# A change to a kernel

A Trainium2 kernel in Tile. Each change is traced through the code before it is run; then its result is given, and at the end why.

## The inputs

From the reference program:

~~~python
D_MODEL = 1024
BATCH = 1
SEQ = 128
DEPTH = 2
DEC_BATCH = 1
DEC_SEQ = 512
PAST_LEN = 128
GRID_W = 64
N_EVEN = (DEPTH + 1) // 2
N_ODD = DEPTH // 2
N_SUB = 3
HEAD_DIM = 64
N_RET = 8
RET_DK = 64
RET_DV = 64
RET_CHUNK = 128
RET_GN_EPS = 1e-5
N_Q = 8
N_KV = 2
Q_GROUP = N_Q // N_KV
Q_BLOCK = 128
ROPE_THETA = 10000.0
N_NA = 16
NA_KR_MAX = 8
NA_KC = 16
D_FF = 2816
EPS = 1e-6
RET_W = N_RET * RET_DK
RET_VW = N_RET * RET_DV
GQA_W = N_Q * HEAD_DIM
KV_W = N_KV * HEAD_DIM
AB_IN = 2 * RET_W + 2 * RET_VW + GQA_W + 2 * KV_W
AB_SPLITS = (RET_W, 2 * RET_W, 2 * RET_W + RET_VW, 2 * RET_W + 2 * RET_VW,
             2 * RET_W + 2 * RET_VW + GQA_W, 2 * RET_W + 2 * RET_VW + GQA_W + KV_W)
AB_OUT = RET_VW + GQA_W
NA_W = N_NA * HEAD_DIM
kernel_name = 'hybrid_flow_retention_gqa_natten'
_drawn_inputs = setup_inputs
def setup_inputs(seed: int = 0) -> dict:
    key = jax.random.key(seed)
    ks = jax.random.split(key, 26)
    def nrm(i, shape, scale):
        return jax.random.normal(ks[i], shape, jnp.float32) * scale
    D = D_MODEL
    decay_logit = jnp.log(2.0 ** (5.0 + jnp.arange(N_RET, dtype=jnp.float32)) - 1.0)
    return {
        'x_prompt': nrm(0, (BATCH, SEQ, D), 1.0),
        'x_sample': nrm(1, (DEC_BATCH, DEC_SEQ, D), 1.0),
        'cache_gqa_k': nrm(2, (DEC_BATCH, N_EVEN, PAST_LEN, N_KV, HEAD_DIM), 1.0),
        'cache_gqa_v': nrm(3, (DEC_BATCH, N_EVEN, PAST_LEN, N_KV, HEAD_DIM), 1.0),
        'state_ret_fwd': nrm(4, (DEC_BATCH, N_EVEN, N_RET, RET_DK, RET_DV), 0.5),
        'state_ret_bwd': nrm(5, (DEC_BATCH, N_EVEN, N_RET, RET_DK, RET_DV), 0.5),
        'cache_na_k': nrm(6, (DEC_BATCH, N_ODD, PAST_LEN, N_NA, HEAD_DIM), 1.0),
        'cache_na_v': nrm(7, (DEC_BATCH, N_ODD, PAST_LEN, N_NA, HEAD_DIM), 1.0),
        'c': nrm(8, (DEC_BATCH, D), 1.0),
        'c_ctx': nrm(9, (D,), 1.0),
        'mod_w': nrm(10, (DEPTH, D, 3 * N_SUB * D), 0.5 * D ** -0.5),
        'mod_b': nrm(11, (DEPTH, 3 * N_SUB * D), 0.02),
        'norm_pre': 1.0 + nrm(12, (DEPTH, N_SUB, D), 0.02),
        'norm_post': 1.0 + nrm(13, (DEPTH, N_SUB, D), 0.02),
        'ffn_w_in': nrm(14, (DEPTH, 2, D, 2 * D_FF), D ** -0.5),
        'ffn_w_out': nrm(15, (DEPTH, 2, D_FF, D), D_FF ** -0.5),
        'ab_w_in': nrm(16, (N_EVEN, D, AB_IN), D ** -0.5),
        'ab_w_out': nrm(17, (N_EVEN, AB_OUT, D), AB_OUT ** -0.5),
        'ret_decay_fwd': decay_logit[None, :] + nrm(18, (N_EVEN, N_RET), 0.1),
        'ret_decay_bwd': decay_logit[None, :] + nrm(19, (N_EVEN, N_RET), 0.1),
        'ret_gn': 1.0 + nrm(20, (N_EVEN, RET_VW), 0.02),
        'gqa_q_norm': 1.0 + nrm(21, (N_EVEN, HEAD_DIM), 0.02),
        'gqa_k_norm': 1.0 + nrm(22, (N_EVEN, HEAD_DIM), 0.02),
        'na_w_qkv': nrm(23, (N_ODD, D, 3 * NA_W), D ** -0.5),
        'na_w_out': nrm(24, (N_ODD, NA_W, D), NA_W ** -0.5),
        'na_rpb': nrm(25, (N_ODD, N_NA, 2 * NA_KR_MAX - 1, 2 * NA_KC - 1), 0.1),
    }
def setup_inputs(seed=0):
    import zlib
    import numpy as np
    out = dict(_drawn_inputs(seed))
    spreads = {}
    factors = {'cache_gqa_k': 5.477,
     'cache_gqa_v': 4.189,
     'norm_post': 5.704,
     'ret_gn': 8.0,
     'gqa_q_norm': 8.0,
     'gqa_k_norm': 3.494,
     'na_rpb': 5.276}
    for name, (base, spread) in spreads.items():
        noise = np.random.default_rng([zlib.crc32(name.encode()), seed]).standard_normal(out[name].shape)
        drawn = base * np.exp(spread * noise) if base else spread * noise
        out[name] = __import__('jax').numpy.asarray(drawn.astype(out[name].dtype))
    for name, factor in factors.items():
        out[name] = (out[name] * factor).astype(out[name].dtype)
    return out
~~~

## The kernel

This version passes the check below. Parts that the changes do not touch are left out, as marked.

~~~python
import itertools
from contextlib import ExitStack
import concourse.bass as bass
import concourse.tile as tile
from concourse import mybir
from concourse._compat import with_exitstack
F32 = mybir.dt.float32
F32R = mybir.dt.float32r
BF16 = mybir.dt.bfloat16
AF = mybir.ActivationFunctionType
ALU = mybir.AluOpType
AX = mybir.AxisListType
D = 1024
NK = D // 128
NT = 5
TOK = NT * 128
SAMPLE, PROMPT = 0, 1
D_FF = 2816
N_FF = D_FF // 128
PARTS = (2, 4, 4, 4, 4, 4)
EPS = 1e-6
W_BUFS = 5
# ... lines 23 to 28 stand in the diff
        self.nc, self.raw_pool, self.w_pool, self.specs = nc, raw_pool, w_pool, specs
        self.raws, self.ready = [], []
        self.n_dma = self.n_split = self.n_get = self.n_done = 0
        self.late, self.extra = late, {}
        self.limit = W_BUFS
    def load(self):
        if self.n_dma == len(self.specs):
            return
        k, n, srcs = self.specs[self.n_dma][1]
        raw = self.raw_pool.tile([128, 1024], F32, tag="raw", name="raw", bufs=RAW_BUFS)
        view = raw[:, :k * n].rearrange("p (k n) -> p k n", k=k)
        for p0, np_, c0, src in srcs:
            self.nc.sync.dma_start(out=view[p0:p0 + np_, :, c0:c0 + src.shape[-1]], in_=src)
        self.raws.append(raw)
        self.n_dma += 1
    def _room(self):
# ... lines 45 to 47 left out
        if key in self.late:
            return key in self.extra
        held = [k for k, _ in self.specs[self.n_done:self.n_split] if k not in self.late]
        return len(held) < self.limit
    def pump(self):
        while self.n_dma < min(len(self.specs), self.n_split + RAW_BUFS):
            self.load()
        while self._room():
            self.split()
            self.load()
    def split(self):
        key, (k, n, _) = self.specs[self.n_split]
        raw = self.raws.pop(0)
        if key in self.late:
            hi, lo = self.extra.pop(key)()
        else:
            hi = self.w_pool.tile([128, 1024], F32R, tag="whi", name="whi", bufs=W_BUFS)
            lo = self.w_pool.tile([128, 1024], F32R, tag="wlo", name="wlo", bufs=W_BUFS)
        self.nc.scalar.copy(hi[:, :k * n], raw[:, :k * n])
        self.nc.vector.tensor_tensor(
            out=lo[:, :k * n], in0=raw[:, :k * n], in1=hi[:, :k * n].bitcast(F32), op=ALU.subtract
        )
        self.ready.append(
            (hi[:, :k * n].rearrange("p (k n) -> p k n", k=k), lo[:, :k * n].rearrange("p (k n) -> p k n", k=k))
        )
        self.n_split += 1
    def get(self, key):
        assert self.specs[self.n_get][0] == key, (self.specs[self.n_get][0], key)
        self.n_get += 1
        return self.ready.pop(0)
# ... lines 78 to 80 left out
PASSES = ((0, 0), (0, 1), (1, 0))
GROUPS = ((0, 384), (384, 256))
def whole(src):
    return src.shape[1], src.shape[2], [(0, 128, 0, src)]
def kblock(w, k0, nk, c0, n):
    return w[k0 * 128:(k0 + nk) * 128, c0:c0 + n].rearrange("(k p) n -> p k n", p=128)
def merge(a, b, idle=None):
    ta, tb = sum(c for c, _ in a), sum(c for c, _ in b)
    qa, qb = [g for _, g in a], [g for _, g in b]
    da = db = 0.0
    while qa or qb:
        use_a = qa and (not qb or da * tb <= db * ta)
        q = qa if use_a else qb
        cost = next(q[0], None)
        if idle and not qa:
            idle()
        if cost is None:
            q.pop(0)
        elif use_a:
            da += cost
        else:
            db += cost
@with_exitstack
def hybrid_flow_kernel(ctx: ExitStack, tc: tile.TileContext, I, O, subs=None):
    nc = tc.nc
    subs = subs or [(l, s) for l in range(2) for s in range(3)]
    const = ctx.enter_context(tc.tile_pool(name="const", bufs=1))
    state = ctx.enter_context(tc.tile_pool(name="state", bufs=1))
    dram = ctx.enter_context(tc.tile_pool(name="dram", bufs=1, space=bass.MemoryType.DRAM))
    wpool = ctx.enter_context(tc.tile_pool(name="w", bufs=1))
    tokp = ctx.enter_context(tc.tile_pool(name="tok", bufs=2))
    small = ctx.enter_context(tc.tile_pool(name="small", bufs=4))
    cur = {}
    def bank(shape=(128, 512), dtype=F32):
        return cur["ps"].tile(list(shape), dtype, tag="ps", name="ps")
    def psum_pool():
        return tc.tile_pool(name="psum", bufs=8, space=bass.MemoryType.PSUM, reuse_waits="tile")
    def big(tag, shape, dtype=F32):
        return tokp.tile(list(shape), dtype, tag=tag, name=tag)
    specs = []
    def ffn_parts():
        f0, out = 0, []
        for n in PARTS:
            out.append(list(range(f0, f0 + n)))
            f0 += n
        return out
    late = set()
    def ffn_specs(l, j):
        wi, wo = I["ffn_w_in"][l, j], I["ffn_w_out"][l, j]
        first = not specs
        if first:
            for q in range(NK // 2):
                srcs = [(0, 128, 256 * u, kblock(wi, 2 * q, 2, u * D_FF, 256)) for u in range(2)]
                specs.append((("first", q), (2, 512, srcs)))
        for p, fts in enumerate(ffn_parts()):
            for f in fts if p or not first else ():
                for u in range(2):
                    specs.append((("in", l, j, f, u), whole(kblock(wi, 0, 8, u * D_FF + f * 128, 128))))
            if p < len(PARTS) - 1:
                for h in range(2):
                    for f in fts[::2]:
                        specs.append((("out", l, j, f, h), whole(kblock(wo, f, 2, h * 512, 512))))
            else:
                for f in fts:
                    specs.append((("out", l, j, f), whole(kblock(wo, f, 1, 0, 1024))))
                late.update(("out", l, j, f) for f in fts[-2:])
    AB_COLS = {"q": 0, "k": 512, "v": 1024, "g": 1536}
    def ab_specs():
        w, wo = I["ab_w_in"][0], I["ab_w_out"][0]
        for j in range(5):
            if j < 4:
                for n in "qkvg":
                    specs.append((("ab", n, j), whole(kblock(w, 0, 8, AB_COLS[n] + 128 * j, 128))))
            if j > 0:
                for n in GQA_BESIDE[j - 1]:
                    c0 = {"k": 2560, "v": 2688}.get(n)
                    specs.append((("gqa", n), whole(kblock(w, 0, 8, 2048 + 128 * n if c0 is None else c0, 128))))
        for k in (0, 2):
            for h in range(2):
                specs.append((("mo", 0, k, h), whole(kblock(wo, k, 2, h * 512, 512))))
        for j in (0, 2):
            for h in range(2):
                srcs = []
                for g in range(2):
                    r0 = 512 + 256 * g + 64 * j
                    src = wo[r0:r0 + 128, h * 512:(h + 1) * 512].rearrange("(k p) n -> p k n", p=64)
                    srcs.append((64 * g, 64, 0, src))
                specs.append((("mo", 0, 4 + j, h), (2, 512, srcs)))
        late.update(("mo", 0, k, h) for k, h in OUT_LATE)
    def na_specs():
        w, wo = I["na_w_qkv"][0], I["na_w_out"][0]
        for j in range(8):
            for n in range(3):
                specs.append((("na", n, j), whole(kblock(w, 0, 8, 1024 * n + 128 * j, 128))))
        for k in range(0, NK, 2):
            for h in range(2):
                specs.append((("mo", 1, k, h), whole(kblock(wo, k, 2, h * 512, 512))))
        late.update(("mo", 1, k, h) for k, h in OUT_LATE)
# ... lines 179 to 183 left out
    ident = const.tile([128, 128], F32, name="ident")
# ... lines 185 to 199 left out
    hT = [state.tile([128, NK, TOK], F32R, name=f"hT{i}") for i in range(2)]
    modrows = [[dram.tile([2, D], F32, name=f"mod{l}_{r}") for r in range(9)] for l in range(2)]
    nc.scalar.activation(out=cc, in_=craw, func=AF.Silu)
    def split(src, hi, lo):
        a = nc.scalar.copy(hi, src)
        return a, nc.vector.tensor_tensor(out=lo, in0=src, in1=hi.bitcast(F32), op=ALU.subtract)
# ... lines 206 to 210 left out
    def mod_gen(pool, todo):
        N, NQ = 512, 4
        units = [(l, r, h, q) for l, r in todo for h in range(D // N) for q in range(NQ)]
        raws, late = {}, []
        def load(i):
            if i < len(units):
                l, r, h, q = units[i]
                raw = pool.tile([128, 2, N], F32, tag="mraw", name="mraw", bufs=2)
# ... lines 219 to 221 left out
        for i, (l, r, h, q) in enumerate(units):
            load(i + 1)
            raw = raws.pop(i)
# ... lines 225 to 238 left out
            if q == NQ - 1:
                row = pool.tile([128, 256], F32, tag="mrow1", name="mrow1", bufs=2)
                c0 = r * D + h * N
# ... lines 242 to 248 left out
                def reduce(acc=acc, l=l, r=r, h=h, row=row):
# ... lines 250 to 258 left out
                    for c in range(2):
                        dst = modrows[l][r][c, h * N:(h + 1) * N].rearrange("(e n) -> e n", e=2)
# ... lines 261 to 295 left out
        for m, (src, c0, n) in zip(ms, pieces):
# ... lines 297 to 305 left out
    def post_norm(t, pieces, G, last=False):
        yg = big("tok", [128, D])
        r = rstd(pieces)
        for i, (src, c0, n) in enumerate(pieces):
            eng = nc.vector if src.space == bass.MemoryType.PSUM or (last and i) else nc.gpsimd
            eng.tensor_tensor(out=yg[:, c0:c0 + n], in0=src, in1=G[cond_of(t)][:, c0:c0 + n], op=ALU.mult)
        for c0, n in [(c0, n) for _, c0, n in pieces] if last else [(0, D)]:
# ... lines 313 to 321 left out
        ps = [bank([128, 4, 128]) for _ in range(2)]
# ... lines 323 to 338 left out
    def tail(emit, pieces, G, nxt, m, mid=None):
# ... lines 340 to 348 left out
        def turn(t):
            if nxt is not None:
                return to_feature(t, xn[t], m)
# ... lines 352 to 366 left out
    def finish(t):
        dst = O["y_sample"][0, t * 128:(t + 1) * 128, :] if t < 4 else O["y_prompt"][0]
# ... lines 369 to 391 left out
    def ffn(fp, l, s, pending, side, nxt, banks0=None):
# ... lines 393 to 395 left out
        G = m = None
# ... lines 397 to 412 left out
        for p, fts in enumerate(parts):
# ... lines 414 to 459 left out
            if p == 2:
                G = load_gate(l, s, 0.5)
# ... lines 462 to 472 left out
            if not last:
                for h in range(2):
                    ws = [stream.get(("out", l, j, f, h)) for f in fts[::2]]
                    for tiles in ((0, 1, 2), (3, 4)):
# ... lines 477 to 483 left out
                        for t in tiles:
                            dst = yacc[t][:, h * 512:(h + 1) * 512]
# ... lines 486 to 489 left out
            else:
# ... lines 491 to 504 left out
                def emit(t):
                    acc = [bank() for _ in range(2)]
                    cols = [slice(h * 512, (h + 1) * 512) for h in range(2)]
# ... lines 508 to 517 left out
                    for h in range(2):
                        dst = yacc[t][:, cols[h]]
# ... lines 520 to 525 left out
    def start(sp, l, s):
# ... lines 527 to 534 left out
        def load(ct):
            for kk in range(2):
                raw = raws[ct, kk] = sp.tile([128, 4, 2, 128], F32, tag="raw", name="raw", bufs=8)
# ... lines 538 to 553 left out
        for t in range(NT):
            xn = pre_norm(t)
            for half in range(2):
                ps = bank([128, 4, 128])
                for k in range(4):
                    c0 = (4 * half + k) * 128
# ... lines 560 to 659 left out
    def evac(banks, dst, scale=None):
# ... lines 661 to 665 left out
    def evac_f32(banks, dst, func=AF.Copy):
        for grp, (o, n) in enumerate(GROUPS):
            nc.scalar.activation(out=dst[:, o:o + n], in_=banks[grp], func=func)
    def mixer_ab(mp, mctx, pending, nxt):
        rctx, gctx = ExitStack(), ExitStack()
        rp = rctx.enter_context(tc.tile_pool(name="ret", bufs=1, reuse_waits="tile"))
        xctx = ExitStack()
        xp = xctx.enter_context(tc.tile_pool(name="retx", bufs=1, side="right", reuse_waits="tile"))
        def mt(shape=(128, TOK), dtype=F32):
            return mp.tile(list(shape), dtype, tag="m", name="m", bufs=10)
        def rt(shape=(128, TOK), dtype=F32):
            return rp.tile(list(shape), dtype, tag="r", name="r", bufs=6)
        def wt(tag, shape, dtype=F32):
            return wpool.tile(list(shape), dtype, tag=tag, name=tag, bufs=W_BUFS)
# ... lines 680 to 715 left out
        jobs, after = [], []
# ... lines 717 to 725 left out
        def project(j, banks=None):
            out = {}
            def steps():
                bs = banks
                for half, names in enumerate(("qk", "vg")):
# ... lines 731 to 736 left out
                    if half == 0:
# ... lines 738 to 740 left out
                        kp = out["kp"] = rp.tile([128, 128], F32, tag="kp", name="kp", bufs=2)
# ... lines 742 to 759 left out
        def retain(j, pr):
            def scores(hh, jt):
                qk, r = pr["qk"], slice(64 * hh, 64 * hh + 64)
                ps = bank()
                for n, (a, b) in enumerate(PASSES):
                    nc.tensor.matmul(
                        out=ps, lhsT=qk[r, 2 + a, jt * 128:(jt + 1) * 128], rhs=qk[r, b, 0:512],
                        start=(n == 0), stop=(n == 2),
                    )
                st = wt("wlo", [128, 512])
                nc.vector.tensor_tensor(
                    out=st, in0=ps, in1=tab[hh][:, 384 - 128 * jt:896 - 128 * jt], op=ALU.mult
                )
                S = wt("whi", [128, 2, 512], F32R)
                split(st, S[:, 0, :], S[:, 1, :])
                return S
# ... lines 776 to 801 left out
            def steps():
# ... lines 803 to 806 left out
                v2 = big("tok", [128, NT, 2, 128], F32R)
                pa, pb = bank([128, 4, 128]), bank([128, 1, 128])
# ... lines 809 to 819 left out
                items = [(hh, jt) for hh in range(2) for jt in range(4)]
# ... lines 821 to 833 left out
                nc.tensor.transpose(pk, pr["kp"], ident)
# ... lines 835 to 895 left out
        def group_norm(j, o, gate):
# ... lines 897 to 911 left out
            def back():
                pa, pb = spare_bank([128, 4, 128]), spare_bank([128, 128])
# ... lines 914 to 924 left out
        def token_major(gT):
            pa, pb = bank([128, 4, 128]), bank([128, 128])
# ... lines 927 to 929 left out
        def heads_in(n, gT):
# ... lines 931 to 934 left out
            def turn():
                pa, pb = token_major(gT)
                nc.scalar.copy(gt[:, 0:4].rearrange("p t h d -> p (t h d)"), pa)
                nc.scalar.copy(gt[:, 4].rearrange("p h d -> p (h d)"), pb)
# ... lines 939 to 952 left out
            def rope():
                t2 = tmp[:, 1, 0:512].rearrange("p (t h d) -> p t h d", t=4, h=2)
                for hh in range(2):
                    src = gt[:, 0:4, hh, :].rearrange("p t (a b e) -> p t a b e", a=2, b=2)
                    dst = t2[:, :, hh, :].rearrange("p t (a b e) -> p t a b e", a=2, b=2)
# ... lines 958 to 964 left out
            return [turn, norm, wait, scale, rope]
        def values_in(vT):
            def load():
                nc.sync.dma_start(out=v[:, 5, :], in_=I["cache_gqa_v"][0, 0].rearrange("s h d -> s (h d)"))
            def turn():
                pa, pb = token_major(vT)
                nc.scalar.copy(v[:, 0:4, :], pa)
                nc.scalar.copy(v[:, 4, :], pb)
                nc.sync.dma_start(out=O["new_gqa_v"][0, 0].rearrange("s h d -> s (h d)"), in_=v[:, 4, :])
            return [load, turn]
        def keys_in(gt):
            cache = mt([128, 1, 2, 64])
# ... lines 977 to 991 left out
            def turn(key, part, h, last):
                blk = st[key, part].rearrange("p b u d -> p b (u d)")
                n = blk.shape[1] // 2
                for i in range(0, n, 4):
                    m = min(4, n - i)
                    ps = bank([128, 4, 128], F32R)
                    for t in range(m):
                        nc.tensor.transpose(ps[:, t, :], blk[:, 2 * (i + t) + h, :], ident_r)
                    src = ps[:, 0:m, :].rearrange("p t d -> p (t d)").bitcast(F32)
                    if key == "c":
                        dst = kT2[:, part, h, 512:640]
                    elif i == 4:
                        dst = kPT[:, part, h, :]
                    else:
                        dst = kT2[:, part, h, 0:512]
                    if h:
                        nc.vector.tensor_copy(dst, src)
                    else:
                        nc.scalar.copy(dst, src)
                if last:
                    st.pop((key, part))
# ... lines 1013 to 1021 left out
        def queries_in(j):
# ... lines 1023 to 1027 left out
            def turn(hh):
                if hh == 0 and j % 2 == 0:
                    for i in range(2):
                        qT[2 * j + i] = mt(dtype=F32R)
                ps = spare_bank([128, 4, 128], F32R)
                for t in range(4):
                    nc.tensor.transpose(ps[:, t, :], stk[:, t, hh, :], ident_r)
                dst, src = qT[2 * j + hh][:, 0:512], ps.rearrange("p t d -> p (t d)").bitcast(F32)
                if hh:
                    nc.vector.tensor_copy(dst, src)
                else:
                    nc.scalar.copy(dst, src)
# ... lines 1040 to 1066 left out
        pr, gen = project(0, banks)
# ... lines 1068 to 1074 left out
        for j in range(4):
# ... lines 1076 to 1084 left out
            if j < 3:
                nx, gen = project(j + 1)
                beside.insert(0, (26100, gen))
            merge(beside, [(22000, retain(j, pr))], job)
            pr = nx
# ... lines 1090 to 1092 left out
        gp = gctx.enter_context(tc.tile_pool(name="gqa", bufs=1, reuse_waits="tile"))
# ... lines 1094 to 1101 left out
        with tc.tile_pool(name="psa", bufs=2, space=bass.MemoryType.PSUM, reuse_waits="tile") as pp:
            def pt_bank(shape=(128, 4, 128), dtype=F32):
                return pp.tile(list(shape), dtype, tag="pt", name="pt", bufs=3)
            spare_bank = pt_bank
            ptag = [0]
            def pt_tile():
                ptag[0] ^= 1
                return big(("tok", "xn")[ptag[0]], [128, 512])
            def scores(h, t, total):
                ps = pp.tile([128, 2, 512], F32, tag="sc", name="sc", bufs=2)
                q = qT[h][:, t * 128:(t + 1) * 128]
                for c in range(2):
                    for p in range(2):
                        nc.tensor.matmul(
                            out=ps[:, c, 0:320], lhsT=q, rhs=kT2[:, p, h // 4, c * 320:(c + 1) * 320],
                            start=(p == 0), stop=(p == 1),
                        )
                nb = small.tile([128, 1], F32, tag="nb", name="nb")
                nc.vector.tensor_reduce(out=nb, in_=ps[:, :, 0:320], axis=AX.XY, op=ALU.max)
                nc.vector.tensor_scalar(out=nb, in0=nb, scalar1=-0.125, scalar2=None, op0=ALU.mult)
                n = next(count) % 10
                P = gp.tile([128, 2, 320], F32, tag="P", name="P", bufs=6) if n < 6 else mt([128, 2, 320])
                nc.scalar.activation(out=P, in_=ps[:, :, 0:320], func=AF.Exp, scale=0.125, bias=nb, accum_out=total)
                return P.rearrange("p a b -> p (a b)")
            def turn(Ps, kt):
                ps = pt_bank()
                for i in range(4):
                    nc.tensor.transpose(ps[:, i, :], Ps[i][:, kt * 128:(kt + 1) * 128], ident)
                PT = pt_tile()
                if kt % 2:
                    nc.scalar.copy(PT, ps.rearrange("p i q -> p (i q)"))
                else:
                    nc.vector.tensor_copy(PT, ps.rearrange("p i q -> p (i q)"))
                return PT
            def weigh(acc, PT, kt):
                for g in range(2):
                    nc.tensor.matmul(
                        out=acc[64 * g:64 * g + 64, :], lhsT=v[:, kt if kt < 4 else 5, 64 * g:64 * g + 64],
                        rhs=PT[:, 256 * g:256 * g + 256], start=(kt == 0), stop=(kt == 4),
                    )
            def prompt():
                Ps = []
                for g in range(2):
                    ps = pp.tile([128, 4, 128], F32, tag="sc", name="sc", bufs=2)
# ... lines 1146 to 1153 left out
                    P = mt([128, 4, 128])
                    nc.vector.tensor_reduce(out=nb, in_=ps, axis=AX.X, op=ALU.max)
                    nc.vector.tensor_scalar(out=nb, in0=nb, scalar1=-0.125, scalar2=None, op0=ALU.mult)
                    for i in range(4):
                        nc.scalar.activation(
                            out=P[:, i, :], in_=ps[:, i, :], func=AF.Exp, scale=0.125, bias=nb[:, i], accum_out=sm[:, i]
                        )
                    nc.vector.reciprocal(out=sm, in_=sm)
                    nc.vector.tensor_tensor(out=P, in0=P, in1=sm.to_broadcast([128, 4, 128]), op=ALU.mult)
                    Ps.append(P)
                yield
                PT = []
                for g in range(2):
                    ps = pt_bank()
                    for i in range(4):
                        nc.tensor.transpose(ps[:, i, :], Ps[g][:, i, :], ident)
                    PT.append(pt_tile())
                    (nc.vector.tensor_copy if g else nc.scalar.copy)(PT[g], ps.rearrange("p i q -> p (i q)"))
                yield
                acc = pp.tile([128, 512], F32, tag="av", name="av", bufs=1)
                for g in range(2):
                    nc.tensor.matmul(
                        out=acc[64 * g:64 * g + 64, :], lhsT=v[:, 4, 64 * g:64 * g + 64], rhs=PT[g],
# ... lines 1177 to 1179 left out
                split(acc, hT[0][:, 4:8, 512:640], hT[1][:, 4:8, 512:640])
                yield
            units = [(h, q) for h in range(4) for q in range(2)]
            items = [(h + 4 * g, 2 * q + i) for h, q in units for g in range(2) for i in range(2)]
            side, Ps, sums, count = prompt(), [], {}, itertools.count()
            def more():
                n = len(Ps)
                if n < len(items):
                    if n % 4 == 0:
                        sums[n // 4] = small.tile([128, 4, 1], F32, tag="sums", name="sums", bufs=3)
                    Ps.append(scores(*items[n], sums[n // 4][:, n % 4]))
            for _ in range(4 + AHEAD):
                more()
            for n, (h, q) in enumerate(units):
                sm = sums.pop(n)
                nc.vector.reciprocal(out=sm, in_=sm)
                diag = wt("wlo", [128, 4, 128])
                nc.gpsimd.tensor_tensor(
                    out=diag, in0=ident.unsqueeze(1).to_broadcast([128, 4, 128]), in1=sm.to_broadcast([128, 4, 128]),
                    op=ALU.mult,
                )
                acc = pp.tile([128, 2, 256], F32, tag="av", name="av", bufs=1)
# ... lines 1202 to 1206 left out
                for kt in range(5):
                    PT = turn(Ps[4 * n:4 * n + 4], kt)
                    if kt:
                        weigh(acc[:, 0], late, kt - 1)
# ... lines 1211 to 1213 left out
                    late = PT
                weigh(acc[:, 0], late, 4)
                rs = wt("whi", [128, 2, 256])
                nc.scalar.copy(rs[:, 0], acc[:, 1])
                nc.vector.tensor_tensor(out=rs[:, 1], in0=acc[:, 0], in1=rs[:, 0], op=ALU.mult)
                split(rs[:, 1], *(hT[i][:, 4 + h, 256 * q:256 * q + 256] for i in range(2)))
                if n >= 4:
                    next(side, None)
                if n == 5:
                    G = load_gate(0, 1, 1.0)
        open_psum()
        stream.limit = W_BUFS
        gctx.close()
        wo = mctx.enter_context(tc.tile_pool(name="wo0", bufs=1, reuse_waits="tile"))
        return out_proj(0, wo, G, nxt, m)
    rel = dram.tile([16, 128, 384], F32, name="rel")
    def spread_bias(after):
# ... lines 1231 to 1233 left out
        zero = big("tok", [1, PAD])
# ... lines 1235 to 1238 left out
        nc.gpsimd.dma_start(out=flat[:, PAD + 16 * 465:], in_=zero)
        nc.gpsimd.dma_start(
            out=flat[:, PAD:PAD + 16 * 465], in_=I["na_rpb"][0].rearrange("h a b -> (h a b)").unsqueeze(0)
        )
        ap = flat[0:1, :]
        for c in range(16):
            nc.gpsimd.dma_start(
                out=rows[c], in_=bass.AP(ap.tensor, ap.offset + PAD - 1 - c, [[31, 240], [1, 48]])
            )
        by_head = rows.rearrange("c (h u) d -> h c u d", h=16)
        for r in range(8):
            nc.gpsimd.dma_start(
                out=rel[:, 16 * r:16 * r + 16, :].rearrange("h c (a d) -> h c a d", a=8), in_=by_head[:, :, 7 - r:15 - r]
# ... lines 1252 to 1279 stand in the diff
                    nc.gpsimd.tensor_tensor(
# ... lines 1281 to 1290 stand in the diff
                nc.sync.dma_start(out=t[:, i, :], in_=src[:, 128 * j:128 * j + 128])
            return t
        def project(j, banks=None):
            out = {"cache": load_ctx(j)}
            def steps():
                bb = banks[0:2] if banks else pair_banks()
                if not banks:
                    for u in range(2):
                        yield from col_steps(stream.get(("na", u, j)), bb[u])
                        if u == 0:
                            stream.done()
                q = out["q"] = ip.tile([128, 2, TOK], F32R, tag="q", name="q", bufs=2)
                k = out["k"] = ip.tile([128, 2, 896], F32R, tag="k", name="k", bufs=2)
                for src, dst in zip(by_block(bb[0]), zip(*(by_block_of(q[:, i, 0:512], q[:, i, 512:640]) for i in range(2)))):
                    split(src, *dst)
                for src, dst in zip(by_block(bb[1]), zip(*(by_block_of(k[:, i, 128:640], k[:, i, 768:896]) for i in range(2)))):
                    split(src, *dst)
                kp = out["kp"] = ip.tile([128, 128], F32, tag="kp", name="kp", bufs=2)
                nc.scalar.copy(kp, bb[1][1][:, 128:256])
                if not banks:
                    stream.done()
                bv = banks[2] if banks else pair_banks()[0]
                if not banks:
                    yield from col_steps(stream.get(("na", 2, j)), bv)
                vT = out["vT"] = mt()
                for src, dst in zip(by_block(bv), by_block_of(vT[:, 0:512], vT[:, 512:640])):
                    nc.scalar.copy(dst, src)
                if not banks:
                    stream.done()
                yield 10
            return out, steps()
        def by_block(banks):
            grid = [x_.rearrange("p (r m c) -> p r m c", c=16, m=4) for x_ in (banks[0], banks[1][:, 0:128])]
            return grid + [banks[1][:, 128:256]]
# ... lines 1325 to 1355 stand in the diff
                for i, (a, b) in enumerate(PASSES):
                    nc.tensor.matmul(
# ... lines 1358 to 1364 stand in the diff
                    out=P[:, 0:n], in0=ps[:, 0:n], in1=bias[hh][:, c0:c0 + n], scale=0.125, scalar=-3.0e38,
                    op0=ALU.add, op1=ALU.max, accum_out=mx,
                )
                nc.vector.tensor_scalar(out=mx, in0=mx, scalar1=-1.0, scalar2=None, op0=ALU.mult)
# ... lines 1369 to 1376 stand in the diff
                    nc.tensor.transpose(
# ... lines 1378 to 1400 stand in the diff
                    r = slice(64 * hh, 64 * hh + 64)
                    for n, (a, b) in enumerate(PASSES):
                        nc.tensor.matmul(
                            out=ps[hh], lhsT=pr["q"][r, a, 512:640], rhs=pr["k"][r, b, 768:896],
                            start=(n == 0), stop=(n == 2),
# ... lines 1406 to 1412 stand in the diff
                for hh in range(2):
                    nc.scalar.activation(
                        out=P[:, hh, :], in_=ps[hh], func=AF.Exp, scale=0.125, bias=nb[:, hh], accum_out=sm[:, hh]
# ... lines 1416 to 1470 stand in the diff
        load_bias(1)
        banks, _ = lead([("na", n, 0) for n in range(3)] + [None], pending)
        bias = [big("xn", [128, 1280]) for _ in range(2)]
# ... lines 1474 to 1479 stand in the diff
        stream.limit = 3
        stream.done(3)
# ... lines 1482 to 1488 stand in the diff
                for i in range(7):
                    split(cTs[i], hT[0][:, i, :], hT[1][:, i, :])
                for _ in attend(j, pr):
                    pass
# ... lines 1493 to 1499 stand in the diff
    def open_psum():
        cur["ctx"] = ExitStack()
        cur["ps"] = cur["ctx"].enter_context(psum_pool())
    open_psum()
    stream = Stream(nc, wpool, wpool, specs, late)
    pending = None
    rows_of = lambda l, s: [(l, 3 * s + r) for r in range(3)]
    for i, (l, s) in enumerate(subs):
        nxt = subs[i + 1] if i + 1 < len(subs) else None
        if s == 1:
            with ExitStack() as mctx:
                mp = mctx.enter_context(tc.tile_pool(name=f"mix{l}", bufs=1, reuse_waits="tile"))
                pending = (mixer_ab if l == 0 else mixer_na)(mp, mctx, pending, nxt)
        else:
# ... lines 1514 to 1519 left out
            if i == 0:
                with tc.tile_pool(name="start", bufs=1) as sp:
                    banks0 = start(sp, l, s)
            with tc.tile_pool(name=f"ffn{l}{s}", bufs=1, reuse_waits="tile") as fp:
                pending = ffn(fp, l, s, pending, (mod_gen(fp, todo), 8 * len(todo) + 2) if todo else None, nxt, banks0)
    cur["ctx"].close()
def host_tables():
# ... lines 1527 to 1529 left out
    t = {"identity": np.eye(128, dtype=f)}
    t["lag"] = (np.arange(896)[None, :] - 384 - p[:, None]).astype(f)
    cols = [128 * n + p + 1 for n in range(4)] + [512 - 128 * n - p for n in range(4)] + [127 - p, p]
    t["posc"] = np.stack(cols, axis=1).astype(f)
    inv = f(10000.0) ** (-np.arange(16, dtype=f) / f(16))
    n = np.arange(512)
    tab = np.zeros((2, 512, 2, 2, 16), f)
    for a, pos in enumerate((n // 64, n % 64)):
# ... lines 1538 to 1543 left out
    for tile_, c0, w in ((0, 0, 32), (1, 0, 48), (3, 32, 32)):
        q = 16 * tile_ + p % 16
        first = np.clip(q - 8, 0, 48)[:, None]
        key = c0 + np.arange(w)[None, :]
        ms.append(np.where((key >= first) & (key < first + 16), 0.0, -1e30))
# ... lines 1549 to 1556 left out
_OUTS = [
    ("y_prompt", (1, 128, 1024)), ("y_sample", (1, 512, 1024)), ("new_gqa_k", (1, 1, 128, 2, 64)),
    ("new_gqa_v", (1, 1, 128, 2, 64)), ("new_ret_fwd", (1, 1, 8, 64, 64)), ("new_ret_bwd", (1, 1, 8, 64, 64)),
    ("new_na_k", (1, 1, 128, 16, 64)), ("new_na_v", (1, 1, 128, 16, 64)),
]
def kernel(**inputs):
    import numpy as _np
    import concourse.bacc as _bacc
    from concourse.bass_utils import run_bass_kernel_spmd as _run
    nc = _bacc.Bacc("TRN2", target_bir_lowering=False, num_devices=1)
    arrays, I, O = {}, {}, {}
    named = {name: _np.ascontiguousarray(inputs[name]) for name in _INS}
    named.update(host_tables())
    for name, a in named.items():
        arrays[f"in_{name}_dram"] = a
        I[name] = nc.dram_tensor(f"in_{name}_dram", a.shape, mybir.dt.from_np(a.dtype), kind="ExternalInput").ap()
    for i, (name, shape) in enumerate(_OUTS):
        O[name] = nc.dram_tensor(f"out_{i}_dram", shape, F32, kind="ExternalOutput").ap()
# ... lines 1575 to 1578 left out
~~~

## The check

Each version is built for the chip and then run in the instruction-level simulator with its race detector on. The run must end, and the outputs must be finite and agree with the reference within bounds. A version can fail by a data race, a semaphore race, a deadlock, NaN or inf, wrong values, a read of memory that it has not written, or a refusal by the build. The simulator fills memory that was never written with NaN and refuses most reads of bytes that still belong to an earlier tile. Tile gives a tile its slot at its first write; tiles of one tag take their slots in the order in which the code first writes them, while other ready work may be reordered; a deadlock over slots is found when the kernel is built. The race detector takes semaphore waits and drains, with what follows from them, as order. Queue order serves between TensorE's matmuls and transposes, except in the row-tile case below; on another engine it does not order a compute instruction's write after an earlier compute instruction's read, whatever the distance. It also counts as data races, when nothing orders them, two engines on one PSUM bank and 32-partition quadrant, reads included; two matmuls from different row tiles of one tiling mode into one bank and quadrant; and two Pool instructions in which different Q7 cores both read or both write the same 16 partitions, the cores being counted from each operand's start partition. A wait on an engine's compute instruction covers its earlier compute instructions. Most reads of SBUF or PSUM bytes last written under another tensor's name are refused, padding included.

## Change 1, to the kernel above

~~~diff
--- before.py
+++ after.py
@@ -23,6 +23,8 @@
 RAW_BUFS = 3
 GQA_BESIDE = (("k", 0), ("v", 1), (2,), (3,))
 AHEAD = 2
+NA_P = 2
+NA_LAG = 4
 OUT_LATE = ((4, 1), (6, 0), (6, 1))
 class Stream:
     def __init__(self, nc, raw_pool, w_pool, specs, late):
@@ -1252,28 +1254,32 @@
             )
     def mixer_na(mp, mctx, pending, nxt):
         def mt(shape=(128, TOK), dtype=F32):
-            return mp.tile(list(shape), dtype, tag="m", name="m", bufs=10)
+            return mp.tile(list(shape), dtype, tag="m", name="m", bufs=9)
         ictx = ExitStack()
         ip = ictx.enter_context(tc.tile_pool(name="na", bufs=1, reuse_waits="tile"))
-        turn_ = [0]
-        def sp(shape):
-            turn_[0] ^= 1
-            return state.tile(list(shape), F32, tag=f"G{turn_[0]}", name=f"G{turn_[0]}")
-        def wt(tag, shape, dtype=F32R):
-            return wpool.tile(list(shape), dtype, tag=tag, name=tag, bufs=W_BUFS)
+        turn_ = itertools.count()
+        def p_tile():
+            n = next(turn_) % (2 + NA_P)
+            if n < 2:
+                return state.tile([128, 2, 512], F32, tag=f"G{n}", name=f"G{n}")
+            return ip.tile([128, 2, 512], F32, tag="P", name="P", bufs=NA_P)
+        def wt(tag, shape):
+            return wpool.tile(list(shape), F32, tag=tag, name=tag, bufs=W_BUFS)
         mask = ip.tile([128, 112], F32, tag="mask", name="mask", bufs=1)
         nc.sync.dma_start(out=mask, in_=I["na_mask"])
         WIN = ((256, 0, 384), (640, 0, 512), (768, 256, 512), (0, 384, 384))
         raw = {}
         def load_bias(h):
-            if h >= 16:
-                return
             t = raw[h] = ip.tile([128, 8, 48], F32, tag="braw", name="braw", bufs=2)
             nc.sync.dma_start(out=t, in_=rel[h].rearrange("p (a c) -> p a c", a=8))
-        def make_bias(h):
-            b, t = bias[h % 2], raw.pop(h)
-            nc.gpsimd.tensor_scalar(out=t, in0=t, scalar1=8.0, scalar2=None, op0=ALU.mult)
-            for c0, n, o, m0 in ((384, 32, 16, 0), (768, 48, 0, 32), (0, 32, 0, 80)):
+        def make_bias(j, m):
+            if j == 8 or m == 2:
+                return
+            for h in (2 * j, 2 * j + 1):
+                b, t = bias[h % 2], raw[h]
+                if m == 0:
+                    nc.gpsimd.tensor_scalar(out=t, in0=t, scalar1=8.0, scalar2=None, op0=ALU.mult)
+                c0, n, o, m0 = ((384, 32, 16, 0), (768, 48, 0, 32), None, (0, 32, 0, 80))[m]
                 for i in range(n // 16):
                     cols = slice(o + 16 * i, o + 16 * i + 16)
                     mk = mask[:, m0 + 16 * i:m0 + 16 * i + 16]
@@ -1281,10 +1287,9 @@
                         out=b[:, c0 + 128 * i:c0 + 128 * i + 128].rearrange("p (a c) -> p a c", a=8),
                         in0=t[:, :, cols], in1=mk.unsqueeze(1).to_broadcast([128, 8, 16]), op=ALU.add,
                     )
-            load_bias(h + 2)
+                if m == 3 and h + 2 < 16:
+                    load_bias(h + 2)
         def load_ctx(j):
-            if j >= 8:
-                return None
             t = ip.tile([128, 2, 128], F32, tag="cache", name="cache", bufs=2)
             for i, n in enumerate(("cache_na_k", "cache_na_v")):
                 src = I[n][0, 0].rearrange("s h d -> s (h d)")
@@ -1325,31 +1330,33 @@
         def by_block_of(sample, prompt):
             grid = sample.rearrange("p (m r c) -> p r m c", m=4, r=8)
             return [grid[:, 0:6], grid[:, 6:8], prompt]
+        queue = []
         def attend(j, pr):
-            v2 = cx = None
-            cT = mt()
-            cTs.append(cT)
+            v2 = big("tok", [128, NT, 128])
+            if j < 7:
+                cTs.append(mt())
             def operands():
-                nonlocal v2, cx
-                v2 = big("tok", [128, 2, NT, 128], F32R)
                 pa, pb = bank([128, 4, 128]), bank([128, 3, 128])
                 for b in range(4):
                     nc.tensor.transpose(pa[:, b, :], pr["vT"][:, 128 * b:128 * b + 128], ident)
-                nc.tensor.transpose(pb[:, 0, :], pr["vT"][:, 512:640], ident)
-                nc.tensor.transpose(pb[:, 1, :], pr["kp"], ident)
-                nc.tensor.transpose(pb[:, 2, :], pr["cache"][:, 0, :], ident)
-                split(pa, v2[:, 0, 0:4, :], v2[:, 1, 0:4, :])
-                cx = ip.tile([128, 2, 128], F32R, tag="cx", name="cx", bufs=2)
+                nc.tensor.transpose(pb[:, 0, :], pr["cache"][:, 0, :], ident)
+                nc.tensor.transpose(pb[:, 1, :], pr["vT"][:, 512:640], ident)
+                nc.tensor.transpose(pb[:, 2, :], pr["kp"], ident)
                 for c0 in (0, 640):
-                    split(pb[:, 2, :], *(pr["k"][:, i, c0:c0 + 128] for i in range(2)))
-                split(pr["cache"][:, 1, :], cx[:, 0, :], cx[:, 1, :])
-                split(pb[:, 0, :], v2[:, 0, 4, :], v2[:, 1, 4, :])
-                new = ip.tile([128, 2, 128], F32, tag="new", name="new", bufs=2)
-                nc.scalar.copy(new, pb[:, 0:2, :])
-                for i, n in enumerate(("new_na_v", "new_na_k")):
+                    split(pb[:, 0, :], *(pr["k"][:, i, c0:c0 + 128] for i in range(2)))
+                nc.scalar.copy(v2[:, 0:4, :], pa)
+                nc.scalar.copy(v2[:, 4, :], pb[:, 1, :])
+                new = ip.tile([128, 128], F32, tag="new", name="new", bufs=2)
+                nc.scalar.copy(new, pb[:, 2, :])
+                for src, n in ((v2[:, 4, :], "new_na_v"), (new, "new_na_k")):
                     dst = O[n][0, 0].rearrange("s h d -> s (h d)")
-                    nc.sync.dma_start(out=dst[:, 128 * j:128 * j + 128], in_=new[:, i, :])
-            def scores(hh, m):
+                    nc.sync.dma_start(out=dst[:, 128 * j:128 * j + 128], in_=src)
+            def result(src, cols):
+                if j < 7:
+                    nc.scalar.copy(cols(cTs[j]), src)
+                else:
+                    split(src, *(cols(hT[i][:, 7, :]) for i in range(2)))
+            def scores(hh, m, P):
                 r = slice(64 * hh, 64 * hh + 64)
                 c0, k0, n = WIN[m]
                 ps = bank()
@@ -1358,7 +1365,6 @@
                         out=ps[:, 0:n], lhsT=pr["q"][r, a, 128 * m:128 * m + 128], rhs=pr["k"][r, b, k0:k0 + n],
                         start=(i == 0), stop=(i == 2),
                     )
-                P = sp([128, 512])
                 mx = small.tile([128, 1], F32, tag="nb", name="nb")
                 sm = small.tile([128, 1], F32, tag="sm", name="sm")
                 nc.vector.tensor_tensor_reduce(
@@ -1369,8 +1375,8 @@
                 nc.scalar.activation(out=P[:, 0:n], in_=P[:, 0:n], func=AF.Exp, bias=mx, accum_out=sm)
                 nc.vector.reciprocal(out=sm, in_=sm)
                 nc.vector.tensor_scalar(out=P[:, 0:n], in0=P[:, 0:n], scalar1=sm, scalar2=None, op0=ALU.mult)
-                return P
-            def turn(m, P, PT):
+                return 160 * (n // 128)
+            def turn(hh, m, P, PT):
                 n = WIN[m][2] // 128
                 ps = bank([128, 4, 128])
                 for i in range(n):
@@ -1378,23 +1384,29 @@
                         ps[:, i if m < 2 else n - 1 - i, :], P[:, 128 * i:128 * i + 128], ident
                     )
                 c0 = (m % 2) * 128
-                split(ps[:, 0:n, :], PT[0][:, 0:n, c0:c0 + 128], PT[1][:, 0:n, c0:c0 + 128])
-            def weigh(hh, pair, PT, acc):
+                if hh:
+                    nc.scalar.copy(PT[hh][:, 0:n, c0:c0 + 128], ps[:, 0:n, :])
+                else:
+                    nc.vector.tensor_copy(PT[hh][:, 0:n, c0:c0 + 128], ps[:, 0:n, :])
+                return 107 * n
+            def weigh(pair, PT):
                 blocks = (0, 1, 2) if pair == 0 else (3, 2, 1)
                 short = slice(128, 256) if pair == 0 else slice(0, 128)
+                acc = bank([128, 256])
                 for slot in range(4):
                     c = short if slot == 3 else slice(0, 256)
-                    for a, b in PASSES:
-                        v = cx[:, a, :] if slot == 0 else v2[:, a, blocks[slot - 1], :]
+                    for hh in range(2):
+                        r = slice(64 * hh, 64 * hh + 64)
+                        v = pr["cache"][:, 1, r] if slot == 0 else v2[:, blocks[slot - 1], r]
                         nc.tensor.matmul(
-                            out=acc[:, hh, c], lhsT=v, rhs=PT[b][:, slot, c],
-                            start=(slot == 0 and (a, b) == (0, 0)), stop=(slot == 3 and (a, b) == PASSES[-1]),
+                            out=acc[r, c], lhsT=v, rhs=PT[hh][:, slot, c], start=(slot == 0), stop=(slot == 3)
                         )
-                r = slice(64 * hh, 64 * hh + 64)
-                dst = cT[r, 0:512].rearrange("p (r m c) -> p m r c", r=8, m=4)[:, 2 * pair:2 * pair + 2]
-                src = acc[r, hh, :].rearrange("p (m r c) -> p m r c", m=2, r=8)
                 for i in range(2):
-                    nc.scalar.copy(dst[:, i], src[:, i])
+                    result(
+                        acc[:, 128 * i:128 * i + 128].rearrange("p (r c) -> p r c", r=8),
+                        lambda t: t[:, 0:512].rearrange("p (r m c) -> p m r c", r=8, m=4)[:, 2 * pair + i],
+                    )
+                return 1800
             def prompt():
                 ps = [bank([128, 128]) for _ in range(2)]
                 for hh in range(2):
@@ -1406,7 +1418,7 @@
                         )
                 nb = small.tile([128, 2, 1], F32, tag="nb2", name="nb2", bufs=2)
                 sm = small.tile([128, 2, 1], F32, tag="sm2", name="sm2", bufs=2)
-                P = sp([128, 2, 128])
+                P = p_tile()[:, :, 0:128]
                 for hh in range(2):
                     nc.vector.tensor_reduce(out=nb[:, hh], in_=ps[hh], axis=AX.X, op=ALU.max)
                 nc.vector.tensor_scalar(out=nb, in0=nb, scalar1=-0.125, scalar2=None, op0=ALU.mult)
@@ -1416,55 +1428,44 @@
                     )
                 nc.vector.reciprocal(out=sm, in_=sm)
                 nc.vector.tensor_tensor(out=P, in0=P, in1=sm.to_broadcast([128, 2, 128]), op=ALU.mult)
-                return P
-            def prompt_out(P):
-                ps = bank([128, 2, 128])
-                for hh in range(2):
-                    nc.tensor.transpose(ps[:, hh, :], P[:, hh, :], ident)
-                PT = [wt(t, [128, 256]) for t in ("whi", "wlo")]
-                split(ps.rearrange("p h q -> p (h q)"), PT[0], PT[1])
-                yield 220
-                acc = bank([128, 2, 128])
-                for n, (a, b) in enumerate(PASSES):
-                    nc.tensor.matmul(
-                        out=acc.rearrange("p h q -> p (h q)"), lhsT=v2[:, a, 4, :], rhs=PT[b],
-                        start=(n == 0), stop=(n == 2),
-                    )
-                for hh in range(2):
-                    r = slice(64 * hh, 64 * hh + 64)
-                    nc.scalar.copy(cT[r, 512:640], acc[r, hh, :])
+                PT = None
+                def turned():
+                    nonlocal PT
+                    ps = bank([128, 2, 128])
+                    for hh in range(2):
+                        nc.tensor.transpose(ps[:, hh, :], P[:, hh, :], ident)
+                    PT = wt("wlo", [128, 2, 128])
+                    nc.scalar.copy(PT, ps)
+                    return 220
+                def weighed():
+                    acc = bank([128, 128])
+                    for hh in range(2):
+                        r = slice(64 * hh, 64 * hh + 64)
+                        nc.tensor.matmul(out=acc[r], lhsT=v2[:, 4, r], rhs=PT[:, hh, :], start=True, stop=True)
+                    result(acc, lambda t: t[:, 512:640])
+                    return 270
+                queue.extend([turned, weighed])
             def steps():
-                for hh in range(2):
-                    make_bias(2 * j + hh)
                 operands()
                 yield 800
-                yield 10
-                items = [(hh, 2 * pair + i) for pair in range(2) for hh in range(2) for i in range(2)]
-                Ps, late, acc, PT = {}, None, None, None
-                for n in range(len(items) + 1):
-                    if n < len(items):
-                        Ps[n] = scores(*items[n])
-                        yield 720
-                    if n >= 1:
-                        hh, m = items[n - 1]
-                        if m % 2 == 0:
-                            PT = [wt(t, [128, 4, 256]) for t in ("whi", "wlo")]
-                            if hh == 0:
-                                acc_new = bank([128, 2, 256])
-                        turn(m, Ps.pop(n - 1), PT)
-                        yield 400
-                        if late:
-                            weigh(*late)
-                            yield 1300
-                            late = None
-                        if m % 2:
-                            late = (hh, m // 2, PT, acc_new)
-                P = prompt()
+                prompt()
                 yield 650
-                weigh(*late)
-                yield 1300
-                yield from prompt_out(P)
-                yield 330
+                for m in range(4):
+                    if m % 2 == 0:
+                        PT = [wt(t, [128, 4, 256]) for t in ("whi", "wlo")]
+                    P = p_tile()
+                    for hh in range(2):
+                        yield scores(hh, m, P[:, hh])
+                        queue.append(lambda hh=hh, m=m, P=P, PT=PT: turn(hh, m, P[:, hh], PT))
+                        if len(queue) > NA_LAG:
+                            yield queue.pop(0)()
+                    if m != 1:
+                        make_bias(j + 1, (0, None, 1, 3)[m])
+                    if m % 2:
+                        queue.append(lambda pair=m // 2, PT=PT: weigh(pair, PT))
+                if j == 7:
+                    while queue:
+                        yield queue.pop(0)()
             return steps()
         cTs = []
         load_bias(0)
@@ -1474,6 +1475,8 @@
         for b in bias:
             for c0 in (256, 640, 1152):
                 nc.gpsimd.memset(b[:, c0:c0 + 128], 0.0)
+        for i in (0, 1, 3):
+            make_bias(0, i)
         pr, gen = project(0, banks)
         for _ in gen:
             pass
@@ -1482,7 +1485,7 @@
         for j in range(8):
             if j < 7:
                 nx, gen = project(j + 1)
-                merge([(19600, gen)], [(16000, attend(j, pr))])
+                merge([(19600, gen)], [(13000, attend(j, pr))])
                 pr = nx
             else:
                 m = load_pre(*nxt) if nxt else None
@@ -1493,7 +1496,6 @@
         stream.limit = W_BUFS
         stream.pump()
         G = load_gate(1, 1, 1.0)
-        split(cTs[7], hT[0][:, 7, :], hT[1][:, 7, :])
         ictx.close()
         wo = mctx.enter_context(tc.tile_pool(name="wo1", bufs=1, reuse_waits="tile"))
         return out_proj(1, wo, G, nxt, m)
~~~

### Trace

1. The diff, in order.
   - New constants: `NA_P = 2`, `NA_LAG = 4`.
   - Tag `m` in `mixer_na` goes from 10 to 9 buffers.
   - `sp` becomes `p_tile`, a cycle of four: `G0`, `G1`, and two turns of tag `P` with `bufs=NA_P`. `wt` is now F32.
   - `make_bias(j, m)` writes one segment of both bias tiles. The prefetch of `braw` moves to segment 3.
   - `load_ctx` loses its guard.
   - A `queue` shared by all attends is added. `v2` is a single F32 copy in tag `tok`, and `cTs` gets a tile only for j < 7.
   - `operands` reorders `pb` and drops `cx`. `result` writes `cTs[j]`, or `hT` when j is 7.
   - `scores` takes P. `turn` copies instead of splitting. `weigh` uses one matmul per head into `acc[r, c]`.
   - `prompt` queues `turned` and `weighed`. `steps` pushes turns and weighs onto the queue and pops some. Only j = 7 drains it.
   - The caller makes bias 0 in advance, changes the merge cost and drops the last split of `cTs[7]`.

2. Bias: does early rewriting damage a window still in use? Segment 0 covers columns 384:640. Of the windows 256:640, 640:1152, 768:1280 and 0:384, only m = 0 reads it, and it is rewritten after m = 0. Segment 1 covers 768:1152, read by m = 1 and 2 and rewritten after m = 2. Segment 3 covers 0:256, read by m = 3 and rewritten after it. Columns 256:384, 640:768 and 1152:1280 come from the memsets. `make_bias(0, i)` follows those memsets. `raw[h]` is scaled once, at m == 0, and `load_bias(h + 2)` stops at 15. The suspicion closes.

3. `load_ctx` without its guard: `project(j + 1)` is called only under `if j < 7`, so the index is at most 7. This closes.

4. Matmul operands: P, PT, `v2` and the cache half are all F32, so lhsT and rhs agree. The heads write `acc` partitions 0:64 and 64:128, which are different quadrants. The Trainium skill's PSUM page says zero regions are per bank and quadrant, so one head's start does not clear the other's bits. Slot 0 starts all 256 columns, and the `short` slot only adds. Both heads contract over all 128 rows, so no row tiles differ. This closes.

5. Tag `m`, 9 buffers: seven `cTs` stay live, plus the vT being read and the vT being written, which makes 9. vT is read only in `operands`, which runs at once. This closes.

6. Queue balance. How many entries go in and out per attend? In: `queue.extend([turned, weighed])` gives 2, the turns give 8 and the weighs give 2, so 12 in all. Out: `if len(queue) > NA_LAG: yield queue.pop(0)()` runs once per score, so at most 8.
   - Attend 0: the length is 4 after m = 0. From m = 1 there are 6 pops, so 6 entries are left.
   - Attend 1: 6 + 12 - 8 = 10. Attend 2: 14. Attend 3: 18. Attend 6: 30.

   The lag is therefore not 4; it grows by 4 per trip. Entries are numbered from 0, twelve per attend: T, W, t00, t01, t10, t11, w0, t20, t21, t30, t31, w1. Pops done after attends 0, 1, 2 and 3: 6, 14, 22, 30.

7. Does the P cycle survive the lag? Attend j uses P tiles 5j (prompt) and 5j+1..5j+4. Tiles 12 and 13 use `G0` and `G1`, following tiles 8 and 9. Tag `P` carries 10, 11, 14, 15.
   - Tile 13 (attend 2, m = 2) needs tile 9 (attend 1, m = 3) released. Its readers are entries 21 and 22. By the end of attend 2, entries 0..21 have been issued, so 22 is still queued.
   - Tile 14 (attend 2, m = 3) needs the slot of tile 10, read by entry 24, which is also still queued.

   In `scores` the bank `ps` is read by the `tensor_tensor_reduce` that first writes P. Both scores of tile 13 and both of tile 14 therefore hold their banks: 4 banks.

8. Attend 3 begins. `operands` takes `pa` and `pb`, and both are copied into `v2` of attend 3. Tag `tok` has two slots, and the `v2` of attend 1 is read by its w1, entry 23, still queued. So `pa` and `pb` are held: 6 banks. `prompt` takes two banks. Its P, tile 15, needs tile 11 (entries 26 and 27), so the exp that reads those banks cannot run: 8 banks. The `psum` pool has 8 buffers of tag `ps`.

9. The next bank written in code order is that of the first score of attend 3, and only then comes `queue.pop(0)()` with entry 22, whose `turn` also needs `bank([128, 4, 128])`. All eight banks are held by work that waits for entries 22, 23, 24 and 26/27, and each of these is issued behind a bank that does not exist. Could reordering break the cycle? Tiles of one tag are first written in code order, so entry 22 cannot take its bank ahead. The project banks in the merge only add demand.

10. Does it rest on `tok` having no other user here? Even with `pa` and `pb` freed, the shortage returns. After the third pop of attend 3 the two prompt banks wait for entry 27, which is the sixth pop. By then six scores of attend 3 hold banks as well: their tiles 16, 17 and 18 need tile 12 (entries 28, 29), tile 13 (later) and tile 14 (later). That is again 2 + 6 = 8 banks before entry 27 gets one. Later attends have longer lags. The cycle closes independently of step 8.

11. The other place: j = 7. The caller runs `split(cTs[i], ...)` for i in 0..6 before `attend(7)`, and the hunk's line numbers leave no line between `load_pre` and that loop. After attend 6, entries 0..53 have been issued. That is attends 0 to 3 in full and six entries of attend 4. `cTs[5]` and `cTs[6]` are not written at all, and the 512 sample columns of `cTs[4]` are not either. Those reads precede the writes, a second fault of kind G. It is met in the run, unless the builder objects to such a read while tracing, which the printed lines do not show.

12. Cache tag, two buffers: `load_ctx(j + 2)` is traced before the queued `weigh` of j. That only delays a DMA; alone it forms no cycle, since later work on its engine can be reordered.

13. Weighing. The bias schedule, operand types and the `m` count hold. The queue takes 12 entries and releases 8 per attend, so P tiles and PSUM banks wait for turns that cannot obtain a bank. This holds on every schedule and is found when slots are assigned in the build. The unwritten `cTs` reads would come second. The forecast is a deadlock over slots.

Verdict before the run: it deadlocks (chance of passing: 3 in 100).

### Result

The version deadlocked.

~~~text
DeadlockException: Deadlock detected!
Tile cache_18279 (needed by I-18280, InstDMACopy from kernel.py::1296) is waiting for a slot of tag 'cache' (without tag= or offset=, a tile's tag is its name) of pool 'na' (bufs=2); all of that tag's slots are held by cache_17503, cache_17880.
Tile braw_18635 (needed by I-18636, InstDMACopy from kernel.py::1274) is waiting for a slot of tag 'braw' (without tag= or offset=, a tile's tag is its name) of pool 'na' (bufs=2); all of that tag's slots are held by braw_18251, braw_18255.
Tile G1_18468 (needed by I-18475, InstCustomDveAnt from kernel.py::1370) is waiting for a slot of tag 'G1' (without tag= or offset=, a tile's tag is its name) of pool 'state' (bufs=1); all of that tag's slots are held by G1_18205.
Tile tok_18678 (needed by I-18708, InstTensorCopy from kernel.py::1347) is waiting for a slot of tag 'tok' (without tag= or offset=, a tile's tag is its name) of pool 'tok' (bufs=2); all of that tag's slots are held by tok_17883, tok_18282.
Tile raw_18974 (needed by I-18975, InstDMACopy from kernel.py::43) is waiting for a slot of tag 'raw' (without tag= or offset=, a tile's tag is its name) of pool 'w' (bufs=3); all of that tag's slots are held by raw_18564, raw_18673, raw_18813.
If the tiles on a line above must be live at the same time, raise bufs= for their tag or give some of them another tag.
  line 1577, in kernel: with tile.TileContext(nc) as tc:
~~~

## Trying a fix

Steps 6 to 9 found it: `if len(queue) > NA_LAG` at 12 in, 8 out. Hence G1_18468 (I-18475) waits for G1_18205 and tok_18678 for two held `tok` slots. A repair must release every excess entry; step 11's `cTs[6]` split must then follow its last `weigh`.

~~~diff
--- before.py
+++ after.py
@@ -1458,5 +1458,5 @@
                         yield scores(hh, m, P[:, hh])
                         queue.append(lambda hh=hh, m=m, P=P, PT=PT: turn(hh, m, P[:, hh], PT))
-                        if len(queue) > NA_LAG:
+                        while len(queue) > NA_LAG:
                             yield queue.pop(0)()
                     if m != 1:
@@ -1490,8 +1490,9 @@
             else:
                 m = load_pre(*nxt) if nxt else None
-                for i in range(7):
+                for i in range(6):
                     split(cTs[i], hT[0][:, i, :], hT[1][:, i, :])
                 for _ in attend(j, pr):
                     pass
+                split(cTs[6], hT[0][:, 6, :], hT[1][:, 6, :])
         stream.limit = W_BUFS
         stream.pump()
~~~

Five entries now cross into the next attend. Each P tile's turns are popped before its slot's next first write, and w1 is popped before `v2` two attends later. The cache load still precedes the previous w1, but that reader needs nothing from it. `cTs[6]` is complete after attend 7, and nine `m` tiles suffice. Remaining risks are the SBUF total, which the deadlock may have hidden, and left-out users of shared tags; neither looks likely to fail. Chance of passing: 85 in 100.

The patched version passed the check.

The run confirms that the bounded queue and the moved `cTs[6]` split build and pass together; no hunk is proven alone, and the patched version was not run on a chip. The patch cures the fault and gives up only an earlier place for that split; with the bounded queue kept, draining `queue` before the splits would be another repair of the early `cTs[6]` read. "Steps 6 to 9 found it" is too wide: 8 and 9 name the wrong bank holders. "must release every excess entry" too: emitting each last `weigh` before the `operands()` two attends later breaks the cache cycle.

## Why change 1 failed

Step 6's backlog is right, but the bank count of steps 8 and 9 is not what closes the cycle. The last weigh of attend 1 is entry 23, emitted only in attend 3, behind `operands()`.

That weigh reads `pr["cache"][:, 1, r]` of attend 1. Tag `cache` has `bufs=2`, so the fourth load, the one for attend 3, waits for it. In attend 3 the first write of `pb` is the transpose of that very cache tile. Tiles of tag `ps` are first written in code order, so the turn and weigh that would free the cache slot stand behind `pb`, and the cycle closes.

The rule is the check's code-order rule for tags, together with the two slots. Before the change each attend emitted its own weighs and read the cached values through `cx`, copied in `operands()`, so no reader crossed into a later attend.

The early `cTs` reads of step 11 fall under another rule: a read must follow, in the code, the write that it needs.

On a chip. The build stops while the instructions are being ordered, so no program exists and nothing reaches a chip.

The trace in hindsight. The backlog was right, but the cycle was closed by a wrong cause. Step 6 decided it.

Step 8, "6 banks" and "8 banks": `pb` holds none, because its first write waits for the cache load, and the two prompt banks stand behind it. Step 9, "All eight banks are held": the message lists no `ps` tile, and the order of that tag behind `pb` suffices. Step 12, "alone it forms no cycle": the load feeds `pb`, and its slot waits for entry 23, behind `pb`; that is a cycle.

Step 7's wait of tile 13 for tile 9 matches the `G1` line. Step 10's bank count is not confirmed.

Step 11's early reads of `cTs` were not run. The patched version lacks that fault: `cTs[0]` to `cTs[5]` are complete before their splits, and the split of `cTs[6]` stands after attend 7, whose pops emit the leftovers of attend 6. There the cache load still precedes the queued weigh, but that weigh is emitted an attend before the `pb` that reads the load.

To carry over. When work is deferred through a queue shared across loop trips, count pushes against pops per trip, then check each deferred reader's tile against its tag's slots. Include a load whose consumer is the first write of a bank standing ahead of the deferred work.
